# A change to a kernel

A Trainium2 kernel in raw Bass. Each change is traced through the code before it is run; then its result is given, and at the end why.

## The inputs

From the reference program:

~~~python
D_MODEL = 1024
BATCH = 1
SEQ = 1024
DEPTH = 2
RG_WIDTH = D_MODEL // 2
RG_BLOCKS = 8
RG_BLOCK = RG_WIDTH // RG_BLOCKS
CONV_WIDTH = 4
RG_C = 8.0
GLA_HEADS = 4
GLA_VDIM = D_MODEL // 2
GLA_KDIM = GLA_VDIM // 2
GLA_HK = GLA_KDIM // GLA_HEADS
GLA_HV = GLA_VDIM // GLA_HEADS
GLA_LOWRANK = 16
GLA_GATE_TAU = 16.0
GLA_CHUNK = 64
EVEN_IN = 2 * RG_WIDTH + 2 * GLA_KDIM + 2 * GLA_VDIM + GLA_LOWRANK
MIX_WIDTH = RG_WIDTH + GLA_VDIM
FOX_HEADS = 16
FOX_HD = D_MODEL // FOX_HEADS
FOX_BLOCK = 128
ODD_IN = 4 * D_MODEL + FOX_HEADS
D_FF = 4 * D_MODEL
N_EVEN = (DEPTH + 1) // 2
N_ODD = DEPTH // 2
ALPHA = (2 * DEPTH) ** 0.25
BETA = (8 * DEPTH) ** -0.25
LN_EPS = 1e-5
RMS_EPS = 1e-6
DEPTH_2 = 1
D_MIX = D_MODEL
D_A = D_MIX // 2
D_B = D_MIX - D_A
HEADS_A = 4
HEAD_DIM_A = D_A // HEADS_A
HEADS_B = 8
CHUNK = 128
CONV_B_WIDTH = 31
D_FF_2 = 2816
CONV_F_WIDTH = 3
D_IN = 2 * D_A + 2 * D_B
DEEPNORM_ALPHA = (2.0 * DEPTH_2) ** 0.25
_first_inputs = second_inputs
def setup_inputs(seed=0):
    out = dict(first_inputs(seed))
    for name, value in second_inputs(seed + 1).items():
        if name != "x":
            out[name + "_2"] = value
    return out
def setup_inputs(seed=0):
    import zlib
    import numpy as np
    out = dict(_drawn_inputs(seed))
    spreads = {}
    factors = {'ev_conv_b': 2.803,
     'ev_rg_ba': 44.453,
     'ev_rg_bx': 31.743,
     'ev_gla_w_up': 2.748,
     'ev_gla_b_up': 8.0,
     'ev_gla_norm_g': 6.141,
     'od_b_f': 32.28,
     'od_q_norm_g': 8.0,
     'od_k_norm_g': 8.0,
     'mlp_b1': 3.722,
     'mlp_b2': 2.675,
     'ln1_g_2': 2.69}
    for name, (base, spread) in spreads.items():
        noise = np.random.default_rng([zlib.crc32(name.encode()), seed]).standard_normal(out[name].shape)
        drawn = base * np.exp(spread * noise) if base else spread * noise
        out[name] = __import__('jax').numpy.asarray(drawn.astype(out[name].dtype))
    for name, factor in factors.items():
        out[name] = (out[name] * factor).astype(out[name].dtype)
    return out
~~~

## The kernel

This version passes the check below. Parts that the changes do not touch are left out, as marked.

~~~python
from contextlib import ExitStack, contextmanager
import numpy as np
import concourse.bass as bass
from concourse import mybir
F32 = mybir.dt.float32
F32R = mybir.dt.float32r
ALU = mybir.AluOpType
ACT = mybir.ActivationFunctionType
P = 128
D = 1024
SEQ = 1024
HALF = 512
NK = D // P
# ... lines 14 to 57 left out
    def done(self, ins):
        ins.then_inc(self.t.sem, 1)
        self.t.take()
# ... lines 61 to 68 left out
def param_rows(A):
# ... lines 70 to 72 left out
    out["ada_b"] = r(A["ada_b"].rearrange("l j n -> (l j n)"))
# ... lines 74 to 89 left out
        self.after = {}
# ... lines 91 to 206 left out
def build(nc, A, out):
    ctx = ExitStack()
    with ctx:
        base = 16512
        end = nc.sbuf_usable_end
        def at(name, shape, offset, dt=F32):
            size = int(np.prod(shape[1:])) * 4
            assert offset + size <= end, (name, offset + size, end)
            return nc.alloc_sbuf_tensor_at(name, shape, dt, offset=offset)
        KB = 1024
# ... lines 217 to 220 left out
        PV_W = 768
        names = {}
        def small(name, shape, dt=F32):
            nonlocal o
            t = at(name, shape, o, dt)
            names[name] = o
            o += (int(np.prod(shape[1:])) * 4 + 31) // 32 * 32
            return t
        PV = small("PV", [P, PV_W])
        VEC = small("VEC", [P, 29 * NK])
        MOD = small("MOD", [P, 4, 24])
        IDENT = small("IDENT", [P, P])
# ... lines 233 to 247 left out
        WL = [at(f"WL{i}", [P, 1024], o + 8 * KB * i + 4 * KB, F32R) for i in range(NSLOT)]
        WR = [at(f"WR{i}", [P, 1024], o + 8 * KB * i + 4 * KB) for i in range(NSLOT)]
        RAW = [at(f"RAW{i}", [P, 1024], o + 4 * KB * i) for i in range(NRAW)]
        scr = {n: o + 8 * KB * (n + 1) for n in range(9)}
        WH.append(at("WHF", [P, P], scr[3] + 64 * KB, F32R))
        WL.append(at("WLF", [P, P], scr[3] + 64 * KB + 512, F32R))
        WR.append(at("WRF", [P, P], scr[3] + 64 * KB + 512))
        PS = nc.alloc_psum_tensor("PS", [P, 8 * HALF], F32)
        bank = lambda i, w=HALF: PS[:, i * HALF:i * HALF + w]
        sems = {}
        def S(name):
            if name not in sems:
                sems[name] = ctx.enter_context(nc.semaphore(name))
            return sems[name]
        prow = param_rows(A)
        pcol, r = {}, 0
        for n, ap in prow.items():
            pcol[n] = r
# ... lines 266 to 271 stand in the diff
        vcol = {}
        def vec(name, w=NK):
            if name not in vcol:
                vcol[name] = (sum(x for _, x in vcol.values()), w)
                assert vcol[name][0] + w <= 29 * NK
            a, w = vcol[name]
            return VEC[:, a:a + w]
        plan = Plan()
        view3 = lambda t, k: t[:, :].rearrange("p (k m) -> p k m", k=k)
        def cols(w, m0, width=P):
            return w.rearrange("(k p) m -> p k m", p=P)[:, :, bass.ds(m0, width)]
        def rows2(w, k0, n, m0, width):
            return w.rearrange("(k p) m -> p k m", p=P)[:, bass.ds(k0, n), m0:m0 + width]
        def tile_m(w, m0_of, width=P):
            if width == P:
                return lambda it, r: [(view3(r, NK), cols(w, m0_of(it)))]
            return lambda it, r: [(r[:, 0:NK * width].rearrange("p (k m) -> p k m", k=NK), cols(w, m0_of(it), width))]
        def tile_row(w, k_of):
# ... lines 290 to 297 left out
        def plan_even():
            tiles = []
            row = lambda r: (r[:, :], GROW[:, :])
            def tile(src, last, gate=None):
                tiles.append((src, EV_AT[last], len(tiles) % 3, gate))
# ... lines 303 to 336 left out
        def plan_odd():
            vg = lambda p: [lambda it, p=p: p * P + 2 * D, lambda it, p=p: p * P + 3 * D]
            def tile(name, p, src, last, gate=None):
                odd_at[name, p] = len(odd_tiles)
                slot = FL_SLOT if name == "fl" else (len(odd_tiles) + 1) % 4
                odd_tiles.append((src, last, slot, gate))
# ... lines 343 to 363 left out
        def plan_spatial():
            w_in, w_out = A["w_in_2"], A["w_out_2"]
            tiles = []
            def tile(src, last):
                tiles.append((src, SP_AT[last], len(tiles) % 4))
# ... lines 369 to 412 left out
        PROW = at("PROW", [P, n_ptile, P], scr[3])
# ... lines 414 to 416 left out
        HL = at("HL", [P, 4, HALF], scr[8] + 8 * KB, F32R)
        FZ = at("FZ", [P, 4, 2 + HALF + 6], scr[6])
        FY = at("FY", [P, 4, HALF], scr[6] + 9 * KB)
        FH = at("FH", [P, 2, SEQ], scr[6] + 17 * KB, F32R)
        FL = at("FL", [P, 2, SEQ], scr[6] + 25 * KB, F32R)
        e0 = scr[3]
        XC = at("XC", [P, SEQ], e0)
        YG = [at(f"YG{i}", [P, SEQ], e0 + (8, 4)[i] * KB) for i in range(2)]
        GR = at("GR", [P, SEQ], e0 + 12 * KB)
        HS = at("HS", [P, SEQ], e0 + 12 * KB)
        GI = at("GI", [P, SEQ], e0 + 16 * KB)
        TH = at("TH", [P, SEQ], e0 + 20 * KB)
        AA = at("AA", [P, SEQ], e0 + 24 * KB)
        XR = at("XR", [P, 3 + SEQ], e0 + 28 * KB)
        MH = at("MH", [P, SEQ], e0 + 37 * KB, F32R)
        ML = at("ML", [P, SEQ], e0 + 41 * KB, F32R)
        ADR = [at(f"ADR{i}", [P, D], e0 + (33, 45, 49)[i] * KB) for i in range(3)]
# ... lines 434 to 440 stand in the diff
        ATT = at("ATT", [P, 2, NT, P], e0)
        ZL = at("ZL", [16, SEQ], e0 + 28 * KB)
        CHM = at("CHM", [P, HALF], e0 + 32 * KB)
        VT = at("VT", [P, NT, 256], e0 + 34 * KB)
        STT_ = at("STT", [P, 16, P], e0 + 42 * KB)
        GMH = [at(f"GMH{i}", [P, SEQ], e0 + (16, 20)[i] * KB, F32R) for i in range(2)]
        GML = [at(f"GML{i}", [P, SEQ], e0 + (24, 54)[i] * KB, F32R) for i in range(2)]
        OO = [at(f"OO{i}", [P, HALF], a) for i, a in enumerate((e0 + 50 * KB, e0 + 52 * KB, e0 + 58 * KB, top + 6 * KB))]
        GSQ = at("GSQ", [P, HALF], top)
        GRS = at("GRS", [P, HALF], top + 2 * KB)
        MASKG = at("MASKG", [P, P], top + 4 * KB)
        WUP = at("WUP", [16, 256], top + 5 * KB)
        DEC = at("DEC", [P, 16], top + 4 * KB + 512)
        d0 = scr[3]
        QH = at("QH", [P, SEQ], d0, F32R)
        QL = at("QL", [P, SEQ], d0 + 4 * KB, F32R)
        KH = at("KH", [P, SEQ], d0 + 8 * KB, F32R)
# ... lines 458 to 492 left out
        n_prow_dma = sum((pcol[n] + ap.shape[0] - 1) // P - pcol[n] // P + 1 for n, ap in prow.items())
        block = ctx.enter_context(nc.Block())
        @block.tensor
        def _(pe):
# ... lines 497 to 552 left out
            def out_item(b, tb, mh, parts, signal=None):
                o = PS[:, b * HALF:(b + 1) * HALF]
# ... lines 555 to 574 left out
            def t_u(n, h, *ks):
                for k in ks:
                    if n:
                        pe.wait_ge(S("xh"), 8 * (n - 1) + 4 * h + 4)
                    b = t_bank(("u", n, h, k))
                    for t in range(4):
                        mm = pe.transpose(b[:, t * P:(t + 1) * P], X[:, 4 * h + t, k * P:(k + 1) * P], IDENT[:, :])
                    mm.then_inc(S("t_done"), 1)
            def t_vector(key, v):
                b = t_bank(key)
                k0 = key[2] % 2 * 4
                for k in range(4):
                    mm = pe.matmul(b[:, k * P:(k + 1) * P], v[:, k0 + k:k0 + k + 1].broadcast_to([P, P]), IDENT[:, :],
                                   start=True, stop=True, skip_group_check=True)
                mm.then_inc(S("t_done"), 1)
            def t_rows(n, *js):
                for j in js:
                    v = (pv("ln2_g_2", 0, NK), pv("ln2_b_2", 0, NK)) if n == 6 else (vec(f"xg{n}"), vec(f"xb{n}"))
                    t_vector(("x", n, j), v[j // 2])
            def t_gate(g):
                for j in range(2):
                    t_vector(("g", g, j), MOD[:, g, 16:24])
            def ada_columns(sums, col, b=7):
                ada_sum.take()
                for i, s in enumerate(sums):
                    mm = pe.matmul(bank(b)[:, col(i)], s, ONES[:, 0:1], start=True, stop=True,
                                   skip_group_check=True)
                mm.then_inc(S("ada_done"), 1)
# ... lines 603 to 618 stand in the diff
                tiles = [(WH[t[2]], WL[t[2]]) for t in ph["tiles"]]
                def up(i, h, fresh=None):
                    if h == 0:
                        w_ready.take()
                    u_item(tiles[i], h, fresh=fresh)
                def down(quad, h, first, take=0):
                    banks = [d_bank() for _ in quad]
                    for q in range(2):
                        if first:
                            h_ready.take(2)
                        if take:
                            w_ready.take(take)
                        for b, (tb, mh) in zip(banks, quad):
                            x = slice((tb % 4) * P, (tb % 4 + 1) * P)
                            t = tiles[4 + 2 * mh + q]
                            for k in range(2):
                                c = slice(k * HALF, (k + 1) * HALF)
                                i = 2 * q + k
# ... lines 637 to 679 left out
                if l == 0:
                    pe.wait_ge(S("mod_ready"), 5)
                up(0, 1)
                up(1, 1)
                t_u(n + 1, 0, 0, 1)
                up(2, 1)
                t_u(n + 1, 0, 2, 3)
                up(3, 1)
                t_u(n + 1, 0, 4, 5)
                down(BY_BLOCK[1][0:4], 1, True)
                t_u(n + 1, 0, 6, 7)
                down(BY_BLOCK[1][4:8], 1, False)
            h_ready = Tally(pe, S("h_ready"), 2)
            def even():
                ph, turn_w = PH["even"], [0]
                def tile():
                    turn_w[0] += 1
                    return w_tile(ph, turn_w[0] - 1)
                def first_x(k):
# ... lines 699 to 704 stand in the diff
                            pe.wait_ge(S("x_in1"), 16)
                        t_u(0, 1, k - 4)
                def first_y(k):
                    if k >= 4:
                        t_u(0, 1, k)
                def gate_row(k):
                    if k == 3:
                        pe.wait_ge(S("mod_ready"), 3)
                        t_gate(0)
                def gates(c):
                    for h in range(2):
                        pe.wait_ge(S("xc_ready"), 2 * c + h + 1)
                        pe.wait_ge(S("wg_in"), 64 * (c + 1))
                        for w in (WGA, WGX):
                            b = a_bank()
                            pe.matmul(bank(b), w[:, :], XC[:, half(h)], start=True, stop=True).then_inc(done, 1)
                def rows(c):
                    t = tile()
                    pe.wait_ge(S("m_ready"), c + 1)
                    out_rows([(t, MH, ML)])
                def mod_columns(r):
                    pe.wait_ge(S("t_free"), T_AT["g", 0, 1] + 1)
                    ada_columns(blocks(ADRS[r % 2]), lambda i: slice(8 * r - 8 + i, 8 * r - 7 + i))
                for c in range(4):
# ... lines 729 to 742 left out
                    gates(c)
                    if c:
                        rows(c - 1)
                    if c >= 2:
                        mod_columns(c - 1)
                t = tile()
                for h in range(2):
                    u_item(t, h, width=16)
                rows(3)
                for p in range(2):
                    if p == 0:
                        pe.wait_ge(S("wup_in"), 16)
                        a_free.wait_at(NA)
                    for h in range(2):
                        b = a_bank()
                        pe.matmul(bank(b), WUP[:, p * P:(p + 1) * P], ZL[:, half(h)],
                                  start=True, stop=True).then_inc(done, 1)
                    for i in range(2):
# ... lines 761 to 771 stand in the diff
                        for t in range(4):
                            mm = pe.transpose(PS[:, b * HALF + t * P:b * HALF + (t + 1) * P],
                                              B[4][:, (4 * g + t) * P:(4 * g + t + 1) * P], IDENT[:, :])
                        mm.then_inc(done, 1)
                    for hh in range(2):
                        r = slice(64 * hh, 64 * hh + 64)
                        for g in range(2):
                            b = d_bank()
                            for t in range(4):
                                c = slice((4 * g + t) * P, (4 * g + t + 1) * P)
                                mm = pe.matmul(PS[:, b * HALF + t * P:b * HALF + (t + 1) * P],
                                               B[3][r, c], B[5][r, c], start=(t == 0), stop=(t == 3),
                                               skip_group_check=True)
                            mm.then_inc(done, 1)
                    def states(t):
                        for e in range(2):
                            b = d_bank()
                            r = slice(64 * e, 64 * e + 64)
                            for i in range(2):
                                mm = pe.matmul(PS[:, b * HALF + i * 256:b * HALF + (i + 1) * 256],
# ... lines 792 to 794 left out
                    def mixed(u):
# ... lines 796 to 798 left out
                        for t in range(4 * h, 4 * h + 4):
                            o = PS[:, b * HALF + (t % 4) * P:b * HALF + (t % 4 + 1) * P]
                            pe.matmul(o, VT[:, t, hh * P:(hh + 1) * P], ATT[:, hh, t, :],
                                      start=(t % 4 == 0), stop=False, skip_group_check=True)
                        for n in range(8 * h, 8 * h + 8):
                            o = PS[:, b * HALF + (n % 8) * 64:b * HALF + (n % 8 + 1) * 64]
# ... lines 805 to 825 left out
                    pe.wait_ge(S("mod_ready"), 4)
# ... lines 827 to 846 left out
            def odd(fresh):
# ... lines 848 to 919 left out
                def scores(n):
# ... lines 921 to 928 left out
                    for c in range(0, w, HALF):
                        e = min(c + HALF, w)
                        o = PS[:, c:e]
# ... lines 932 to 934 left out
                    pe.matmul(PS[:, q], IDENTR[:, :], MASKA[:, :],
                              start=False, stop=True, skip_group_check=True).then_inc(S("od_s"), 1)
                def turn_probs(n):
# ... lines 938 to 941 left out
                    for s in range(tb + 1):
                        if s == 4 and WIDE[n]:
                            pe.wait_ge(S("od_ptd"), WIDE[n])
                        mm = pe.transpose(PS[:, 2 * HALF + s * P:2 * HALF + (s + 1) * P],
                                          PR[n % 2][:, s * P:(s + 1) * P], IDENT[:, :])
# ... lines 947 to 961 left out
                def turn_out(p, g):
# ... lines 963 to 965 left out
                    for t in range(4):
                        mm = pe.transpose(PS[:, 7 * HALF + t * P:7 * HALF + (t + 1) * P],
                                          VG[p % 2][:, 4 * g + t, P:2 * P], IDENT[:, :])
# ... lines 969 to 1036 left out
            def spatial(fresh):
# ... lines 1038 to 1046 left out
                def t_conv(h, *ts):
# ... lines 1048 to 1050 left out
                    for t in ts:
                        b = t_bank(("c", h, t))
                        for c in range(4):
                            mm = pe.transpose(b[:, c * P:(c + 1) * P], CX[:, c, t * P:(t + 1) * P], IDENT[:, :])
                        mm.then_inc(S("t_done"), 1)
                def t_back(h, *cs):
                    pe.wait_ge(S("lb_n"), h + 1)
                    pe.wait_ge(S("sp_cx"), 6 + 2 * h)
                    for c in cs:
                        b = t_bank(("d", h, c))
                        for t in range(4):
                            mm = pe.transpose(b[:, t * P:(t + 1) * P], YT[:, t, c * P:(c + 1) * P], IDENT[:, :])
                        mm.then_inc(S("t_done"), 1)
                def mix(h):
                    pe.wait_ge(S("va_n"), h + 1)
                    for c in range(4):
                        b = sp_d_bank()
                        for t in range(4):
                            mm = pe.matmul(PS[:, b * HALF + t * P:b * HALF + (t + 1) * P],
# ... lines 1070 to 1081 left out
                def t_mix():
                    pe.wait_ge(S("sp_in"), 16)
                    b = t_bank(("w", 0))
                    for hh in range(4):
                        mm = pe.transpose(b[:, hh * P:(hh + 1) * P], WSR[:, hh, :], IDENT[:, :])
# ... lines 1087 to 1206 left out
        def _(act):
# ... lines 1208 to 1234 left out
            def t_u(n, h, *ks):
                ug, ub = (MOD[:, 0, 8:16], MOD[:, 0, 0:8]) if n == 0 else norm_vec(n)
                for k in ks:
                    b = t_take(("u", n, h, k))
                    act.activation(UH[:, k, half(h)], b, ACT.Identity, bias=col(ub, k), scale=col(ug, k))
                    act.activation(b, b, ACT.Identity, bias=col(ub, k), scale=col(ug, k)).then_inc(S("t_free"), 1)
            def t_rows(n, *js):
                for j in js:
                    b = t_take(("x", n, j))
                    act.activation((XG, XB)[j // 2][n][:, half(j % 2)], b, ACT.Copy).then_inc(S("t_free"), 1)
            def t_gate(g):
                for j in range(2):
                    b = t_take(("g", g, j))
                    act.activation(GROW[:, half(j)], b, ACT.Copy).then_inc(S("t_free"), 1)
            act.sem_inc(S("a_free"), NA)
            ev_wa, ev_wx = A["ev_rg_wa"][0], A["ev_rg_wx"][0]
            def gate_blocks(c):
                for w, t in ((ev_wa, WGA), (ev_wx, WGX)):
                    for i in range(2):
# ... lines 1254 to 1260 stand in the diff
                at_row = 0
                while at_row < ap.shape[0]:
                    r = pcol[n] + at_row
# ... lines 1264 to 1279 stand in the diff
            chain.done(act.activation(le, le, ACT.Exp, scale=-1.0))
            act.activation(ll, le, ACT.Ln, bias=1.0).then_inc(S("lam_e"), 1)
            def even():
                go = Tally(act, S("gla_o"))
                def ev_bank(key):
                    gd.wait_at(EV_AT[key] + 1)
                    turn[0] += 1
                    return bank((turn[0] - 1) % NA)
                def issue(*js):
                    for j in js:
                        if j >= 3:
                            act.wait_ge(S("ada_step"), 2 * NK + j - 2)
                        r, k = j // NK, j % NK
                        src = A["ada_w"][0, 0 if r == 0 else 1].rearrange("(k p) m -> p k m", p=P)
                        m = 2 * D if r == 0 else (r - 1) * D
                        act.dma_start(ADR[j % 3][:, :], src[:, k, m:m + D]).then_inc(S(f"ada_in{j % 3}"), 16)
                def xr(c, h):
                    b = ev_bank(("x", c, h))
# ... lines 1298 to 1300 left out
                    act.activation(XR[:, 3 + h * HALF:3 + (h + 1) * HALF], b, ACT.Copy)
# ... lines 1302 to 1308 left out
                        act.wait_ge(S("lam_ready"), 1)
                    else:
                        act.wait_ge(S("m_ready"), c)
                    for h in range(2):
                        free(act.activation(GR[:, half(h)], ev_bank(("ga", c, h)), ACT.Sigmoid, bias=pv("ev_rg_ba", c)))
                        free(act.activation(GI[:, half(h)], ev_bank(("gx", c, h)), ACT.Sigmoid, bias=pv("ev_rg_bx", c)))
                    mine.wait_at(0)
                    act.activation(AA[:, :], GR[:, :], ACT.Exp, scale=vec("lam8", 4)[:, c:c + 1])
                    chain.done(act.activation(TH[:, :], GR[:, :], ACT.Tanh, scale=vec("lam8n", 4)[:, c:c + 1]))
                    act.activation(HS[:, :], AA[:, :], ACT.Square).then_inc(S("rg_a"), 1)
                def root(c):
                    act.wait_ge(S("rg_th"), c + 1)
                    act.activation(TH[:, :], TH[:, :], ACT.Sqrt).then_inc(S("rg_a"), 1)
                def high(c):
                    if c:
                        gd.wait_at(EV_AT["r", c - 1, 15] + 1)
                    act.wait_ge(S("rg_hs"), c + 1)
                    act.activation(MH[:, :], HS[:, :], ACT.Copy).then_inc(S("rg_a"), 1)
# ... lines 1327 to 1334 stand in the diff
                issue(0, 1, 2)
                t_u(0, 1, 0, 1, 2, 3)
                xr(0, 0)
                t_u(0, 1, 4, 5, 6, 7)
                yr(0, 0)
                issue(3)
                xr(0, 1)
                issue(4)
                yr(0, 1)
                issue(5)
                gates(0)
# ... lines 1346 to 1376 stand in the diff
                        bu = pv("ev_gla_b_up", p)
                        act.activation(B[0][:, half(h)], b, ACT.Identity, bias=bu)
                        free(act.activation(B[2][:, half(h)], b, ACT.Abs, bias=bu))
# ... lines 1380 to 1385 stand in the diff
                    act.wait_ge(S("gl"), p + 1)
                    act.activation(B[2][:, :], B[1][:, :], ACT.Exp, scale=1 / 16)
                    act.activation(B[3][:, :], B[1][:, :], ACT.Exp, scale=-1 / 16)
                    act.activation(DEC[:, :], B[1][:, 63::64], ACT.Exp, scale=1 / 16)
                    act.activation(B[4][:, :], B[4][:, :], ACT.Exp, scale=1 / 16).then_inc(S("exps"), 1)
                    for t in range(NT):
                        free(act.activation(VT[:, t, :], ev_bank(("v", p, t))[:, 0:256], ACT.Copy))
                    act.wait_ge(S("qk_ready"), 3 * p + 3)
                    for i in range(2):
                        for h in range(2):
                            free(act.activation(B[2 + i][:, half(h)], ev_bank(("g", p, i, h)), ACT.Silu))
                    def copy_o(u):
                        free(act.activation(OO[u][:, :], ev_bank(("o", p, u)), ACT.Copy))
                    def square(u):
                        mine.wait_at(0)
                        if u:
                            act.wait_ge(S("gla_sum"), 4 * p + u)
                        act.activation(GSQ[:, :], OO[u][:, :], ACT.Square).then_inc(S("gsq"), 1)
                    def root_o(u):
                        act.wait_ge(S("gla_sum"), 4 * p + u + 1)
                        act.activation(GRS[:, :], bank(6 + u % 2), ACT.Sqrt, bias=EPSR[:, :], scale=1.0 / P)\
                            .then_inc(S("gla_std"), 1)
                    def high_o(u):
                        go.take()
                        act.activation(GMH[u % 2][:, half(u // 2)], OO[u][:, :], ACT.Copy).then_inc(S("gmh"), 1)
# ... lines 1411 to 1432 left out
            def mlp(l):
                n = 1 + 2 * l
                def relu(it, h, i):
# ... lines 1436 to 1439 left out
                    b1 = PV[:, bass.ds(it * 4 + (pcol["mlp_b1"] + 32 * l + i), 1)]
# ... lines 1441 to 1459 left out
                if l == 0:
                    act.wait_ge(S("x_res"), res_dve(1))
                    act.wait_ge(S("x_ready"), res_pool(1))
# ... lines 1463 to 1493 left out
            def odd():
# ... lines 1495 to 1508 left out
                def evict(p, u):
# ... lines 1510 to 1513 left out
                    if u >= 8:
                        if p == 1 and u == 8:
                            act.wait_ge(S("x_res"), res_dve(2))
                            act.wait_ge(S("x_ready"), res_pool(2))
                        act.activation(VG[p % 2][:, u - 8, :], b[:, 0:256], ACT.Copy).then_inc(af, 1)
                    elif u % 2 == 0:
# ... lines 1520 to 1525 left out
                        act.activation((QT, KT)[u // 4][:, half(i % 2)], b, ACT.Copy)
# ... lines 1527 to 1531 left out
                def round_qk(p, e):
# ... lines 1533 to 1538 left out
                    for th, t in ((QH, QT), (KH, KT)):
                        act.activation(th[r, :], t[r, :], ACT.Copy).then_inc(S("od_hi"), 1)
# ... lines 1541 to 1553 left out
                def turned(N):
# ... lines 1555 to 1558 left out
                    act.activation(PT[:, 0:w4], bank(2, w4), ACT.Copy).then_inc(S("od_pta"), 1)
                def out_hi(p, g):
                    act.wait_ge(S("od_b7"), 18 * p + 9 * g + 1)
                    act.activation(MOH[:, :], bank(7), ACT.Copy).then_inc(S("od_mh"), 1)
# ... lines 1563 to 1637 left out
            def spatial():
# ... lines 1639 to 1665 left out
                def conv_out(c0, h):
                    act.wait_ge(S("sp_tap"), CONV_B * (c0 + 4 * h + 2))
                    for c in (c0, c0 + 1):
                        act.activation(CX[:, c, :], bank(4 + c), ACT.Copy).then_inc(S("sp_cx"), 1)
                def conv_rows(*ts):
                    for t in ts:
                        act.activation(YT[:, t, :], t_take(("c", 0, t)), ACT.Copy).then_inc(S("t_free"), 1)
# ... lines 1673 to 1694 left out
                def round_mix(h):
                    for c in range(4):
                        act.wait_ge(S("sp_ty"), 4 * h + c + 1)
                        act.activation(UH[:, c, half(h)], UU[:, c, :], ACT.Copy).then_inc(S("smh"), 1)
# ... lines 1699 to 1703 left out
                act.activation(WST[:, :, :], t_take(("w", 0)).rearrange("p (h t) -> p h t", h=4), ACT.Copy)\
# ... lines 1705 to 1707 left out
                act.activation(TY[:, :, :], t_take(("s", 0)).rearrange("p (h t) -> p h t", h=4), ACT.Copy)\
# ... lines 1709 to 1718 left out
                act.wait_ge(S("x_ready"), res_pool(4))
# ... lines 1720 to 1754 left out
            def ffn():
# ... lines 1756 to 1758 left out
                def evict(g, h, between={}):
                    for m in range(4):
# ... lines 1761 to 1763 left out
                        ch = lambda n, r: PV[:, bass.ds(g * 2 + (pcol[n] + 44 * r + (m if m < 2 else 20 + m)), 1)]
                        act.activation(FZ[:, m, 2:2 + HALF], b, ACT.Copy)
# ... lines 1766 to 1773 left out
                    for m in range(2):
                        fp.take()
                        act.activation(FH[:, m, half(h)], FY[:, m, :], ACT.Copy).then_inc(S("fh"), 1)
# ... lines 1777 to 1803 left out
        def _(dve):
# ... lines 1805 to 1877 left out
            def x_ready(n, h):
                if n == 0:
                    dve.wait_ge(S("x_ready"), NT)
                    return
                if h == 0:
                    dve.wait_ge(S("x_res"), res_dve(n))
                dve.wait_ge(S("x_ready"), res_pool(n) - (0 if h else 4))
# ... lines 1885 to 1902 left out
            def modulation(l, src, a=0, b=24):
                ad = pv("ada_b", 24 * l + a, b - a)
                tt(MOD[:, l, a:b], src, ad, ALU.add)
# ... lines 1906 to 1919 left out
            def first_modulation(g):
# ... lines 1921 to 1923 left out
                tt(MOD[:, 0, sh], b[:, 0:4], pv("ada_b", 4 * g, 4), ALU.add)
                tt(MOD[:, 0, sc], b[:, 4:8], pv("ada_b", 8 + 4 * g, 4), ALU.add)
                ts(MOD[:, 0, sc], MOD[:, 0, sc], 1.0, None, ALU.add)
                dve.sem_inc(S("mod_ready"), 1)
# ... lines 1928 to 1930 left out
            dve.wait_ge(S("pv_ready"), 1)
# ... lines 1932 to 1950 left out
            def even():
                steps = [0]
                def ada(count):
                    for _ in range(count):
                        j = steps[0]
                        steps[0] += 1
                        r, k = j // NK, j % NK
                        ada_in[j % 3].take(16)
                        if (r, k) == (3, 0):
                            dve.wait_ge(S("ada_done"), 4)
                        ada_add(ADRS[r % 2][:, :], ADR[j % 3][:, :], k)
# ... lines 1962 to 2011 left out
                ul(0, 0, 4, 5, 6, 7)
                ul(0, 1, 0, 1, 2)
                ada(1)
                ul(0, 1, 3, 4)
                ada(1)
                ul(0, 1, 5, 6)
                ada(1)
                ul(0, 1, 7)
                dve.wait_ge(S("bf_in"), 16 * 5)
                ts(QKG[:, 0:1], QKG[:, 0:1], 0.125, None, ALU.mult)
                conv(0, 0)
                ada(1)
                conv(0, 1)
                ada(2)
                lru_gates(0)
                ada(2)
                lru(0)
# ... lines 2029 to 2048 stand in the diff
                chain.done(dve.memset(CHM[:, ::GLA_CHUNK], 0.0))
                for p in range(2):
                    dve.wait_ge(S("z_ready"), p + 1)
                    chain.done(dve.scalar_tensor_tensor(out=B[0][:, :], in0=B[0][:, :], scalar=0.0, in1=B[3][:, :],
                                                        op0=ALU.min, op1=ALU.subtract))
                    for h in range(2):
                        chain.done(dve.tensor_tensor_scan(B[1][:, half(h)], CHM[:, :], B[0][:, half(h)], 0.0,
                                                          ALU.mult, ALU.add))
                    v16 = lambda t: t[:, :].rearrange("p (n s) -> p n s", s=GLA_CHUNK)
                    last = v16(B[1])[:, :, 63:64].broadcast_to([P, 16, GLA_CHUNK])
                    dve.tensor_tensor(v16(B[4]), last, v16(B[1]), ALU.subtract).then_inc(S("gl"), 1)
                    if p == 0:
                        dve.wait_ge(S("ada_done"), 6)
                        modulation(1, bank(7)[:, 0:24])
                        dve.sem_inc(S("mod_ready"), 1)
                        ln_vectors(1, 1, ALPHA_1, pv("mlp_b2", 0, NK), 1)
                    exps.take()
                    af.wait_at(EV_A["k", p, 1] + 1)
                    dve.tensor_tensor(B[5][:, :], B[5][:, :], B[2][:, :], ALU.mult).then_inc(S("qk_ready"), 1)
                    dve.tensor_tensor(B[3][:, :], B[6][:, :], B[3][:, :], ALU.mult).then_inc(S("qk_ready"), 1)
                    dve.tensor_tensor(B[4][:, :], B[6][:, :], B[4][:, :], ALU.mult).then_inc(S("qk_ready"), 1)
                    for g in range(2):
                        free(dve.tensor_copy(B[6][:, half(g)], ev_bank(("t", p, g))))
                    for hh in range(2):
                        for g in range(2):
                            b = ev_bank(("s", p, hh, g))
                            free(dve.tensor_tensor(ATT[:, hh, 4 * g:4 * g + 4, :],
                                                   b.rearrange("p (t c) -> p t c", t=4),
                                                   MASKG[:, :].unsqueeze(1).broadcast_to([P, 4, P]), ALU.mult))
                    chain.done(dve.memset(STT_[:, 0, :], 0.0))
                    for q in range(4):
                        banks = (ev_bank(("st", p, 2 * q)), ev_bank(("st", p, 2 * q + 1)))
                        for i in range(4):
# ... lines 2082 to 2123 left out
            def mlp(l):
                n = 1 + 2 * l
                ada = [(ada_in[0], 128), (ada_in[1], 128), (ada_step, 16)] if l == 0 else []
# ... lines 2127 to 2146 left out
                x_ready(n, 0)
# ... lines 2148 to 2154 left out
                x_ready(n, 1)
                add_x(BY_COLUMN[1])
                with rounds(dve, 6, (gd, 24), (mine, 16), (hh_ready, 8), *ada) as it:
# ... lines 2158 to 2164 left out
                if l == 0:
# ... lines 2166 to 2168 left out
                    dve.sem_inc(S("mod_ready"), 1)
# ... lines 2170 to 2196 left out
            def odd():
# ... lines 2198 to 2218 left out
                def scores(N):
# ... lines 2220 to 2228 left out
                    dve.tensor_tensor_reduce(out=PR[N % 2][:, 0:w], in0=PS[:, 0:w],
# ... lines 2230 to 2234 left out
                def turned(N):
# ... lines 2236 to 2241 left out
                    dve.tensor_copy(PT[:, HALF:w], PS[:, 3 * HALF:3 * HALF + w - HALF]).then_inc(S("od_ptd"), 1)
# ... lines 2243 to 2257 left out
                def out_unit(p, i, banks=(7,)):
# ... lines 2259 to 2261 left out
                    if i % 8 == 0 and p == 0:
                        x_ready(2, h)
# ... lines 2264 to 2315 left out
            def spatial():
# ... lines 2317 to 2431 left out
                x_ready(4, 0)
                x_ready(4, 1)
# ... lines 2434 to 2461 left out
            def ffn():
# ... lines 2463 to 2468 left out
                def gate_half(g, h, between={}):
                    gd.skip(4)
                    for m in range(4):
                        af.take()
                        w = lambda r: PV[:, bass.ds(g * 2 + (pcol["conv_f_w_2"] + 44 * r + (m if m < 2 else 20 + m)), 1)]
# ... lines 2474 to 2512 left out
                x_ready(5, 0)
                with rounds(dve, D_FF2 // 256 - 1, (gd, 24), (conv, 8), (mine, 16), (af, 8), (silu, 4), (fh, 4),
# ... lines 2515 to 2518 left out
                    x_ready(5, 1)
# ... lines 2520 to 2540 left out
        def _(sp):
            xin = A["x"].rearrange("a (t p) d -> p (a t) d", p=P)
            ada = A["ada_w"][0, 0].rearrange("(k p) m -> p k m", p=P)
            def first_columns(g):
                for k in range(NK):
                    src = ada[:, k, 0:2 * D].rearrange("p (a b c) -> p a b c", a=2, b=2)[:, :, g, :]
                    sp.dma_start(ADS[g][k // 4][:, k % 4, :].rearrange("p (a c) -> p a c", a=2), src)\
# ... lines 2548 to 2556 left out
            for ph in plan.order:
                T = len(ph["tiles"])
                if ph["items"] == 0:
                    for (src, _, slot, _), (name, v) in zip(ph["tiles"], ph["first"]):
                        sp.wait_ge(S(name), v)
                        sp.sem_inc(S("load_turn"), 1)
                        for dst, ap in src(0, WR[slot]):
                            sp.dma_start(dst, ap).then_inc(S(f"raw_in{slot}"), 16)
# ... lines 2565 to 2567 left out
                def load(it):
                    for j, (src, _, _, _) in enumerate(ph["tiles"]):
                        if j == 2 and ph["name"] == "even":
                            first_columns(1)
                            sp.dma_start(X[:, 4:8, :], xin[:, 4:8, :]).then_inc(S("x_in1"), 16)
                            for dst, a in small_loads:
                                sp.dma_start(dst, a).then_inc(S("bf_in"), 16)
                            for dst, a in norm_loads:
                                sp.dma_start(dst, a).then_inc(S("lna_in"), 16)
# ... lines 2577 to 2584 left out
                        for dst, ap in src(0 if it is None else it, RAW[j % NRAW]):
                            sp.dma_start(dst, ap).then_inc(S(f"land_in{j % NRAW}"), 16)
# ... lines 2587 to 2600 left out
        def _(pool):
            chain = Chain(pool, S("pool_chain"))
            pool.memset(PROW[:, n_ptile - 1, :], 0.0).then_inc(S("prow_zero"), 1)
            for t, v in ((IDENT, 0.0), (ONES, 1.0), (MASKC, 1.0), (MASKG, 1.0),
# ... lines 2605 to 2608 left out
            ins = pool.affine_select(out=IDENT[:, :], in_=IDENT[:, :], compare_op=ALU.not_equal, fill=1.0, base=0,
# ... lines 2610 to 2619 left out
            def resid(n, first=None, count=NT):
                pool.wait_ge(S("t_free"), T_AT["x", n, 3] + 1)
                first = RES_DVE[n] if first is None else first
                for t in range(first, min(first + count, NT)):
# ... lines 2624 to 2627 left out
                    pool.tensor_tensor(x, x, XB[n][:, :], ALU.add).then_inc(S("x_ready"), 1)
# ... lines 2629 to 2632 left out
            for ph in plan.order:
                T = len(ph["tiles"])
                def split(it):
                    for j, (src, _, slot, gate) in enumerate(ph["tiles"]):
# ... lines 2637 to 2640 left out
                        if ph["items"]:
                            r = RAW[j % NRAW]
                            parts = src(0, r)
# ... lines 2644 to 2652 left out
                        else:
                            r = WR[slot]
                            parts = src(0, r)
                            raw[slot].take(16 * len(parts))
                        pool.sem_inc(S("split_turn"), 1)
                        if gate is not None:
                            if it is None and ph["name"] in gates:
                                pool.wait_ge(S("t_free"), T_AT["g", gates[ph["name"]], 1] + 1)
                            dst, g = gate(r)
                            gated.done(pool.tensor_tensor(dst, dst, g, ALU.mult))
                            pool.sem_inc(S("split_turn"), 1)
                        n = sum(int(np.prod(d.shape[1:])) for d, _ in parts)
# ... lines 2665 to 2686 left out
_INS = ["x", "c", "ada_w", "ada_b", "ln_g", "ln_b", "ev_w_in", "ev_conv_w", "ev_conv_b", "ev_rg_wa", "ev_rg_ba",
# ... lines 2688 to 2692 left out
_OUTS = [((1, 1024, 1024), "float32")]
def kernel(**inputs):
# ... lines 2695 to 2700 left out
    for name in _INS:
        a = _np.ascontiguousarray(inputs[name])
        arrays[f"in_{name}_dram"] = a
        aps[name] = nc.dram_tensor(f"in_{name}_dram", a.shape, _mybir.dt.from_np(a.dtype), kind="ExternalInput").ap()
    shape, dtype = _OUTS[0]
    out = nc.dram_tensor("out_0_dram", shape, _mybir.dt.from_np(_np.dtype(dtype)), kind="ExternalOutput").ap()
# ... lines 2707 to 2709 left out
~~~

## The check

Each version is built for the chip and then run in the instruction-level simulator with its race detector on. The run must end, and the outputs must be finite and agree with the reference within bounds. A version can fail by a data race, a semaphore race, a deadlock, NaN or inf, wrong values, a read of memory that it has not written, or a refusal by the build. The simulator fills memory that was never written with NaN and refuses most reads of bytes that still belong to an earlier tile. The race detector takes semaphore waits and drains, with what follows from them, as order. Queue order serves between TensorE's matmuls and transposes, except in the row-tile case below; on another engine it does not order a compute instruction's write after an earlier compute instruction's read, whatever the distance. It also counts as data races, when nothing orders them, two engines on one PSUM bank and 32-partition quadrant, reads included; two matmuls from different row tiles of one tiling mode into one bank and quadrant; and two Pool instructions in which different Q7 cores both read or both write the same 16 partitions, the cores being counted from each operand's start partition. A wait on an engine's compute instruction covers its earlier compute instructions. Most reads of SBUF or PSUM bytes last written under another tensor's name are refused, padding included.

## Change 1, to the kernel above

~~~diff
--- before.py
+++ after.py
@@ -266,6 +266,7 @@
             r += ap.shape[0]
         n_prow = r
         n_ptile = (n_prow + P - 1) // P
+        N_FIRST = prow["c"].shape[0] + prow["ada_b"].shape[0]
         assert n_ptile * P <= PV_W and n_prow <= 656
         def pv(name, j=0, w=1):
             return PV[:, pcol[name] + j:pcol[name] + j + w]
@@ -434,7 +435,6 @@
         WGA = at("WGA", [P, P], e0 + 53 * KB)
         WGX = at("WGX", [P, P], e0 + 53 * KB + 512)
         ADRS = [at(f"ADRS{i}", [P, D], (e0 + 54 * KB, top)[i]) for i in range(2)]
-        CROW = at("CROW", [NK, P], e0 + 3 * KB)
         ADS = [[at(f"ADS{g}{i}", [P, 4, D], base + (32 * (i + 1) + 16 * g) * KB) for i in range(2)] for g in range(2)]
         ADSS = [ADRS[1], GROW]
         B = [at(f"B{i}", [P, SEQ], e0 + 4 * KB * i) for i in range(7)]
@@ -603,16 +603,20 @@
             pe.sem_inc(S("o_done"), 2)
             pe.wait_ge(S("consts"), 1)
             pe.wait_ge(S("c_in"), 16)
-            pe.transpose(bank(4, NK), CROW[:, :], IDENT[0:NK, 0:NK]).then_inc(S("ct_done"), 1)
-            pe.wait_ge(S("prow_in"), 16 * n_prow_dma)
-            for i in range(n_ptile):
-                mm = pe.transpose(PS[:, 6 * HALF + i * P:6 * HALF + (i + 1) * P], PROW[:, i, :], IDENT[:, :])
-            mm.then_inc(S("pv_done"), 1)
+            pe.transpose(bank(4, NK), PROW[0:NK, 0, :], IDENT[0:NK, 0:NK]).then_inc(S("ct_done"), 1)
+            pe.wait_ge(S("adab_in"), 16)
+            pe.transpose(bank(5)[:, P:P + N_FIRST], PROW[0:N_FIRST, 0, :], IDENT[0:N_FIRST, 0:N_FIRST]).then_inc(S("ct_done"), 1)
+            pe.wait_ge(S("pv_ready"), 1)
             blocks = lambda t: [t[:, i * P:(i + 1) * P] for i in range(NK)]
             ada_columns(blocks(ADSS[0]), lambda i: slice(i, i + 1), 5)
-            pe.wait_ge(S("pv_ready"), 1)
             pe.wait_ge(S("x_in0"), 16)
             t_u(0, 0, 0, 1, 2, 3)
+            pe.wait_ge(S("prow_in"), 16 * (n_prow_dma - 2))
+            pe.wait_ge(S("mod_ready"), 1)
+            for i in range(n_ptile):
+                o = PS[:, 4 * HALF + (i + i // 3 * 2) * P:4 * HALF + (i + i // 3 * 2 + 1) * P]
+                mm = pe.transpose(o, PROW[:, i, :], IDENT[:, :])
+            mm.then_inc(S("pv_done"), 1)
             def mlp(l):
                 n = 1 + 2 * l
                 ph = PH[f"mlp{l}"]
@@ -699,6 +703,7 @@
                     if k < 4:
                         t_u(0, 0, 4 + k)
                         if k == 3:
+                            pe.wait_ge(S("pv_ready"), 2)
                             ada_columns(blocks(ADSS[1]), lambda i: slice(8 + i, 9 + i), 5)
                     else:
                         if k == 4:
@@ -761,11 +766,11 @@
                         t = tile()
                         for h in range(2):
                             u_item(t, h)
-                        if p == i == 0:
-                            mod_columns(3)
                     ta, tb = tile(), tile()
                     for t in range(NT):
                         token_item(ta, tb, t)
+                        if p == 0 and t == 3:
+                            mod_columns(3)
                     pe.wait_ge(S("qk_ready"), 3 * p + 3)
                     for g in range(2):
                         b = d_bank()
@@ -1254,7 +1259,6 @@
                         act.dma_start(t[64 * i:64 * i + 64, 64 * i:64 * i + 64],
                                       w[bass.ds(2 * c + i, 1), :, :].rearrange("a p n -> (a p) n"))\
                             .then_inc(S("wg_in"), 16)
-            act.dma_start(CROW[:, :], prow["c"]).then_inc(S("c_in"), 16)
             act.wait_ge(S("prow_zero"), 1)
             rest = []
             for n, ap in prow.items():
@@ -1264,16 +1268,23 @@
                     k = min(ap.shape[0] - at_row, P - r % P)
                     rest.append((PROW[r % P:r % P + k, r // P, :], ap[at_row:at_row + k, :]))
                     at_row += k
-            for dst, src in rest[:10]:
+            act.dma_start(*rest[0]).then_inc(S("c_in"), 16)
+            act.dma_start(*rest[1]).then_inc(S("adab_in"), 16)
+            for dst, src in rest[2:10]:
                 act.dma_start(dst, src).then_inc(S("prow_in"), 16)
             act.wait_ge(S("ct_done"), 1)
             act.activation(CS[:, :], bank(4, NK), ACT.Silu).then_inc(S("cs_ready"), 1)
+            act.wait_ge(S("ct_done"), 2)
+            act.activation(PV[:, NK:N_FIRST], bank(5)[:, P + NK:P + N_FIRST], ACT.Copy).then_inc(S("pv_ready"), 1)
             for dst, src in rest[10:]:
                 act.dma_start(dst, src).then_inc(S("prow_in"), 16)
             act.wait_ge(S("consts"), 1)
             act.activation(IDENTR[:, :], IDENT[:, :], ACT.Copy).then_inc(S("ident_r"), 1)
+            act.wait_ge(S("mod_ready"), 1)
+            t_u(0, 0, 0, 1, 2, 3)
             act.wait_ge(S("pv_done"), 1)
-            chain.done(act.activation(PV[:, 0:n_ptile * P], PS[:, 6 * HALF:6 * HALF + n_ptile * P], ACT.Copy))
+            act.activation(PV[:, N_FIRST:3 * P], bank(4)[:, N_FIRST:3 * P], ACT.Copy)
+            chain.done(act.activation(PV[:, 3 * P:6 * P], bank(5)[:, P:4 * P], ACT.Copy))
             act.sem_inc(S("pv_ready"), 1)
             lam, le, ll = pv("ev_rg_lam", 0, 4), vec("le", 4), vec("ll", 4)
             chain.done(act.activation(le, lam, ACT.Abs))
@@ -1327,8 +1338,6 @@
                 def scale_x(*ts):
                     for t in ts:
                         act.activation(X[:, t, :], X[:, t, :], ACT.Copy, scale=ALPHA_1).then_inc(S("x_ready"), 1)
-                act.wait_ge(S("mod_ready"), 1)
-                t_u(0, 0, 0, 1, 2, 3)
                 act.wait_ge(S("mod_ready"), 2)
                 t_u(0, 0, 4, 5, 6, 7)
                 gate_blocks(0)
@@ -1346,31 +1355,32 @@
                 issue(6, 7)
                 scale_x(0, 1, 2, 3)
                 root(0)
-                issue(8)
-                scale_x(4, 5, 6, 7)
-                issue(9, 10)
-                for c, late, wide, end in ((1, (11, 12), (13, 14, 15, 16), (17,)), (2, (18, 19), (20, 21, 22, 23), (24,)),
-                                           (3, (25, 26), (27, 28, 29), (30,))):
+                issue(8, 9, 10)
+                for c in range(1, 4):
+                    j = 6 * c + 5
                     gate_blocks(c)
                     xr(c, 0)
+                    high(c - 1)
                     yr(c, 0)
-                    high(c - 1)
+                    if c == 1:
+                        scale_x(4, 5)
+                    issue(j, j + 1)
                     xr(c, 1)
+                    issue(j + 2)
                     if c == 1:
                         t_gate(0)
+                        scale_x(6, 7)
                     yr(c, 1)
-                    issue(*late)
+                    issue(j + 3, j + 4)
                     gates(c)
-                    issue(*wide)
                     root(c)
-                    issue(*end)
+                    issue(j + 5)
                 act.wait_ge(S("xc_ready"), 8)
                 for h in range(2):
                     free(act.activation(ZL[:, half(h)], ev_bank(("z", h))[0:16], ACT.Copy))
                 high(3)
                 act.wait_ge(S("rg_gx"), 4)
                 act.wait_ge(S("m_ready"), 4)
-                issue(31)
                 for p in range(2):
                     for h in range(2):
                         b = ev_bank(("zu", p, h))
@@ -1380,6 +1390,8 @@
                     mine.wait_at(0)
                     chain.done(act.activation(B[2][:, :], B[2][:, :], ACT.Exp, scale=-1.0))
                     act.activation(B[3][:, :], B[2][:, :], ACT.Ln, bias=1.0).then_inc(S("z_ready"), 1)
+                    if p == 0:
+                        issue(29, 30, 31)
                     for m, t, s in (("q", B[5], 0.125), ("k", B[6], 1.0)):
                         for h in range(2):
                             free(act.activation(t[:, half(h)], ev_bank((m, p, h)), ACT.Copy, scale=s))
@@ -2029,20 +2041,21 @@
                 dve.wait_ge(S("ada_done"), 3)
                 modulation(0, bank(5)[:, 16:24], 16, 24)
                 dve.sem_inc(S("mod_ready"), 1)
-                x_ready(0, 0)
-                for c, a, b in ((1, 2, 4), (2, 2, 4), (3, 2, 3)):
+                for c in range(1, 4):
                     conv(c, 0)
                     low(c - 1)
-                    ada(a)
+                    ada(3)
                     conv(c, 1)
-                    ada(b)
+                    ada(2)
+                    if c == 1:
+                        x_ready(0, 0)
                     rows(c - 1)
                     lru_gates(c)
                     ada(1)
                     lru(c)
                 low(3)
                 rows(3)
-                ada(4)
+                ada(6)
                 exps, gmh = Tally(dve, S("exps")), Tally(dve, S("gmh"))
                 gst = Tally(dve, S("gla_std"))
                 chain.done(dve.memset(CHM[:, :], 1.0))
~~~

### Trace

1. Hunks in order.
 - `N_FIRST` = rows of `c` plus rows of `ada_b`.
 - `CROW` removed.
 - PE: `c` and `ada_b` are transposed from PROW tile 0 into bank 4 and bank 5[P:]. The full PV transposes move from banks 6-7 to banks 4-5, behind `t_u(0, 0, 0..3)` and `mod_ready` 1.
 - PE: second `ada_columns` waits `pv_ready` 2.
 - PE: `mod_columns(3)` moves behind token 3.
 - ACT: `c_in`, `adab_in`, two-stage PV copies, early `t_u`.
 - ACT `even`: `issue`, `scale_x` and `high` reordered; 29-31 go after `z_ready`.
 - DVE: `ada` counts 3, 2, 1 and a final 6; `x_ready(0, 0)` moves.

2. Sizes. `ada_b` is 2·2·3·1024 values, 96 rows of 128, which agrees with `24 * l` for l = 0 to 3. `c` is 8 rows, so `N_FIRST` = 104. The code takes `c` as rows 0-7 and `ada_b` as rows 8-103. The head of `param_rows` is left out, but `ada_b` is printed near its start. `rest[0]` and `rest[1]` are then one DMA each, leaving n-2 on `prow_in`: `16 * (n_prow_dma - 2)` matches.

3. CROW's replacement. `PROW[0:NK, 0, :]` is written under the name PROW by `rest[0]`, then `c_in` 16 is waited. `PROW[0:104]` also needs `adab_in` 16, waited next. The full transposes add all of `prow_in`. The zeroed last tile is ordered through `prow_zero`, which ACT waits on before any of these DMAs.

4. New PV layout: i = 0,1,2 give bank 4 columns 0, 128, 256. i = 3,4,5 give offsets 5, 6, 7 blocks, so bank 5 columns 128-511. ACT reads bank 4 [104:384] and bank 5 [128:512]. Is the last block written? Only with `n_ptile` = 6. `PV_W` 768 and the bound 656 (above 640) fit six tiles; the full row list is not printed. `PV[:, 0:8]` is no longer written; no printed line reads `c` from PV.

5. Bank 5 collisions. ACT's first read carries `pv_ready` 1, and PE waits for it before `ada_columns` into columns 0-7. DVE reads those in `first_modulation(0)`, then raises `mod_ready` 1, which PE waits on before the new transposes. The next PE write into bank 5 waits `pv_ready` 2, raised after `chain.done` of the second copy. Do the transposes erase the ada sums? Per the Trainium skill's PSUM page, `first_mm` clears bits over the bank, not data, and columns 0-23 are not written. No pair is left unordered.

6. Bank 4. ACT's Silu read precedes the `pv_ready` 1 instruction on ACT, so PE's wait covers it. After `pv_done`, PE may start the first x item while ACT copies bank 4. `NA` is not printed. Should the ring reach bank 4 as a fifth bank, its first use would be gates(0), behind `xc_ready`, hence behind ACT's `xr` and the copy. Which banks `t_bank` uses is left out; the old wait on the PV copy from 6-7 before `t_u` suggests 6 and 7.

7. Startup deadlock. PE raises `ct_done` 1 and 2; ACT gives `cs_ready` and `pv_ready` 1; DVE's printed wait is `pv_ready` 1. PE's `ada_columns` leads to DVE's `mod_ready` 1, then ACT's `t_u`, then PE's PV transposes, `pv_done`, and lam. Could DVE wait for `lam_e` before `first_modulation(0)` or before the first `ul`? Lam now follows `mod_ready` 1 and `t_u`, so this would close a cycle if the t banks need `ul` to be freed. Those DVE lines are left out. The same gap hides whether DVE reads other PV columns behind `pv_ready` 1. No printed line shows either.

8. PV readers that are printed: lam follows on ACT itself. Gate biases and `conv` follow `xr` on ACT, itself later than the copies. `first_modulation` and `modulation(0, ...)` use only `ada_b`.

9. `ada` totals. Prefix: 3+1+2+2 = 8 (steps 0-7). Loop: 6 each, steps 8-13, 14-19, 20-25. The end takes 26-31. ACT issues 0-10, then 11-16, 17-22, 23-28, then 29-31. Both reach 32.

10. Trip c=1. `issue(j)` needs step j-3. ACT copies `xr(1,0)`, then `high(0)`, then issues 11, 12 (steps 8, 9). DVE does conv(1,0), low(0), then 8, 9, 10, all issued before the loop. `high(0)` precedes the issue, so low can run. Issue 13 needs 10; 14, 15 need 11, 12, done after conv(1,1), whose `xr(1,1)` is already copied. Issue 16 needs 13, done between `lru_gates(1)` and `lru(1)`, so `root(1)` does not block it.

11. Trip c=3. Issues 23, 24 need 20, 21, whose data came at c=2. Then 25 needs 22; 26, 27 need 23, 24. Step 24 is (3,0) and waits `ada_done` 4, from `mod_columns(1)` at PE c=2. That needs step 15, done at c=2. `mod_columns(2)` needs step 23, which DVE does before waiting at 24. No cycle.

12. `high(c - 1)` before `yr(c,0)`: the `rg_a` order stays gates, root, high. Its PE wait is for rows(c-2), issued in the previous trip. Bank turns are unaffected, as `high` takes none. `x_ready(0, 0)` needs eight scales: 0-3, 4-5, and 6-7 before `yr(1,1)`. It stands before DVE's first rows(0).

13. Tail. ACT issues 29-31 after `z_ready` 1, needing steps 26-28, whose data is already issued. Do ADR writes hit newer tensors? ADR[0] at e0+33 KB covers half of CHM and part of VT; ADR[1] and ADR[2] meet STT and OO. CHM's memset follows `ada(6)` on DVE, as it followed `ada(4)` with the same final steps. ACT's VT copies wait `gl`, later on DVE. STT and OO are later still.

14. `mod_columns(3)` after token 3: it needs step 31, which DVE finishes before waiting `z_ready`. DVE waits `ada_done` 6 only after raising `gl`. ACT can therefore pass `gl`, do the exps and free VT banks whatever `NA` is, so PE reaches token 3. ADRS[1] shares bytes with GSQ, but the squares follow `("o", ...)` items later on PE. DVE's bank 7 read ends before `qk_ready`, on which PE waits before its d banks.

15. Every printed dependency closes. The riskiest new access is the PV transpose into bank 5 beside the ada sums, closed by `pe.wait_ge(S("mod_ready"), 1)` and by the later wait for `pv_ready` 2. What remains is hidden DVE startup order around `lam_e` and PV reads behind `pv_ready` 1. A pass is forecast, with deadlock as the leading alternative.

Verdict before the run: it passes the check (chance of passing: 69 in 100).

### Result

The version passed the check.

## Why change 1 passed

A near version read memory that it had not written, or went out of bounds:

~~~text
RuntimeError: Attempt to read data for psum tensor PS (id: 1) accessed memory that's partially uninitialized
~~~

From that version to this one:

~~~diff
--- before.py
+++ after.py
@@ -615,5 +615,5 @@
             pe.wait_ge(S("mod_ready"), 1)
             for i in range(n_ptile):
-                o = PS[:, 4 * HALF + (i + i // 3) * P:4 * HALF + (i + i // 3 + 1) * P]
+                o = PS[:, 4 * HALF + (i + i // 3 * 2) * P:4 * HALF + (i + i // 3 * 2 + 1) * P]
                 mm = pe.transpose(o, PROW[:, i, :], IDENT[:, :])
             mm.then_inc(S("pv_done"), 1)
@@ -1391,9 +1391,9 @@
                     chain.done(act.activation(B[2][:, :], B[2][:, :], ACT.Exp, scale=-1.0))
                     act.activation(B[3][:, :], B[2][:, :], ACT.Ln, bias=1.0).then_inc(S("z_ready"), 1)
+                    if p == 0:
+                        issue(29, 30, 31)
                     for m, t, s in (("q", B[5], 0.125), ("k", B[6], 1.0)):
                         for h in range(2):
                             free(act.activation(t[:, half(h)], ev_bank((m, p, h)), ACT.Copy, scale=s))
-                        if p == 0 and m == "q":
-                            issue(29, 30, 31)
                     act.wait_ge(S("gl"), p + 1)
                     act.activation(B[2][:, :], B[1][:, :], ACT.Exp, scale=1 / 16)
@@ -2056,5 +2056,5 @@
                 low(3)
                 rows(3)
-                ada(3)
+                ada(6)
                 exps, gmh = Tally(dve, S("exps")), Tally(dve, S("gmh"))
                 gst = Tally(dve, S("gla_std"))
@@ -2072,5 +2072,4 @@
                     dve.tensor_tensor(v16(B[4]), last, v16(B[1]), ALU.subtract).then_inc(S("gl"), 1)
                     if p == 0:
-                        ada(3)
                         dve.wait_ge(S("ada_done"), 6)
                         modulation(1, bank(7)[:, 0:24])
~~~

The easiest place to break is the new map from PROW tiles to PSUM. ACT evicts `bank(4)[:, N_FIRST:3 * P]`, then `bank(5)[:, P:4 * P]`, which is columns 128 to 511. PE's `(i + i // 3 * 2)` sends tiles 0 to 2 to blocks 0, 1, 2 of bank 4, and tiles 3, 4, 5 to blocks 5, 6, 7. Those last three are bank 5 columns 128, 256 and 384, exactly the range read, so PV 384 to 767 receives tiles 3 to 5.

The near version had `(i + i // 3)`: tiles 3, 4, 5 went to blocks 4, 5, 6, that is bank 5 columns 0 to 383. The printed writers of bank 5 at that stage reach only columns 0 to 7 and 128 to 231 besides, so columns 384 to 511 stayed unwritten. The message, "partially uninitialized" on `PS`, names no instruction; ACT's second PV copy is the likely reader. That refusal is the simulator's rule. By the code alone the near map would also have put tiles 4 and 5 where tiles 3 and 4 belong (not run to that point).

Order holds as well: PE waits `mod_ready` 1 before these transposes and `pv_ready` 2 before the next sums in bank 5.

On a chip. No chip run of this version is shown, and a pass in the simulator leaves that open.

The trace in hindsight. Step 4 decided it: it recounted "offsets 5, 6, 7 blocks", set them against bank 5 [128:512] and asked whether the last block is written. Step 15 names the ordering in bank 5 as riskiest, while the near run broke on that coverage.

Recounted, `ada` takes 8 + 18 + 6 = 32 steps and ACT issues 0 to 31; both agree with steps 9 to 14.

Steps 2, 4, 6 and 7 rested on left-out lines: the row order, `n_ptile`, the bank rings, and DVE's start-up. The pass shows no start-up cycle through `lam_e` in this run. With the near run leaving the last block unwritten, it also supports `n_ptile` being 6.

To carry over. When staged PSUM data moves to new columns, write out the index formula for every tile and compare the written columns with the slice the evicting copy reads, last block included. Then check the waits that protect other data in the same bank.
